# A change to a kernel

A Trainium2 kernel in raw Bass. Each change is traced through the code before it is run; then its result is given, and at the end why.

## The inputs

From the reference program:

~~~python
D_MODEL = 1024
BATCH = 1
SEQ = 256
DEPTH = 2
CHUNK = 64
Q_BLOCK = 128
MLA_HEADS = 8
MLA_NOPE = 64
MLA_ROPE = 32
MLA_V = 64
Q_LORA = 384
KV_LORA = 256
ROPE_THETA = 10000.0
SB_HEADS = 8
SB_DIM = 64
C_HEADS = 16
C_DIM = 64
LEFT_CHUNKS = 8
BAND = (LEFT_CHUNKS + 1) * CHUNK
REL_CLIP = 256
D_FF = -(-8 * D_MODEL // (3 * 256)) * 256
EVEN_IN = Q_LORA + KV_LORA + MLA_ROPE + 3 * SB_HEADS * SB_DIM
MIX_EVEN = MLA_HEADS * MLA_V + SB_HEADS * SB_DIM
MIX_ODD = C_HEADS * C_DIM
N_EVEN = (DEPTH + 1) // 2
N_ODD = DEPTH // 2
RMS_EPS = 1e-6
DEPTH_2 = 1
HEAD_DIM = 64
W_BR = D_MODEL // 2
N_BRANCH = 3
H_A = W_BR // HEAD_DIM
MOBA_BLOCK = 256
MOBA_TOPK = 3
MOBA_QCHUNK = 32
DIL_PAIRS = ((128, 1), (512, 4), (2048, 16))
N_DIL = len(DIL_PAIRS)
H_B = W_BR // HEAD_DIM
DIL_QCHUNK = 64
H_C = W_BR // HEAD_DIM
KV_C = 2
SWA_WINDOW = 128
N_BUCKETS = 32
REL_MAX_DIST = 2048
H_TOT = H_A + N_DIL * H_B + H_C
OFF_A = 0
OFF_B = H_A
OFF_C = H_A + N_DIL * H_B
EPS = 1e-6
def setup_inputs(seed=0):
    out = dict(first_inputs(seed))
    for name, value in second_inputs(seed + 1).items():
        if name != "x":
            out[name + "_2"] = value
    return out
def setup_inputs(seed=0):
    import zlib
    import numpy as np
    out = dict(_drawn_inputs(seed))
    spreads = {}
    factors = {'ev_g_cq': 8.0,
     'ev_g_ckv': 6.355,
     'od_rel_bias': 4.66,
     'ln_g_2': 8.0,
     'qk_g_2': 8.0,
     'sinks_2': 189.834,
     'rel_bias_2': 2.863}
    for name, (base, spread) in spreads.items():
        noise = np.random.default_rng([zlib.crc32(name.encode()), seed]).standard_normal(out[name].shape)
        drawn = base * np.exp(spread * noise) if base else spread * noise
        out[name] = __import__('jax').numpy.asarray(drawn.astype(out[name].dtype))
    for name, factor in factors.items():
        out[name] = (out[name] * factor).astype(out[name].dtype)
    return out
~~~

## The kernel

This version passes the check below. Parts that the changes do not touch are left out, as marked.

~~~python
import math
from contextlib import ExitStack
import numpy as np
import concourse.bass as bass
from concourse import mybir
P = 128
TB = 2
S = TB * P
D = 1024
KT = D // P
FF = 2816
FT = 256
NF = FF // FT
UNIT = 2048
RING = 3
HD = 64
MLA_QK = 96
BR = 512
# ... lines 19 to 22 left out
STICK_TOP = 30.0 * HD ** 0.5
# ... lines 24 to 30 left out
class Ordinals:
    def __init__(self):
# ... lines 33 to 35 left out
        self.pair = 0
# ... lines 37 to 43 left out
def build_program(nc, x, w_in0, g_cq, w_uq, g_ckv, w_ukv, w_out0, w_qkv, rel_band, w_out1, g_mix, g_ffn,
# ... lines 45 to 48 left out
    rel_rows = nc.dram_tensor("rel_rows", [40, REL], f32, kind="Internal").ap()
    ctx = ExitStack()
    with ctx:
        def sb(name, shape, dt=f32):
            return ctx.enter_context(nc.sbuf_tensor(name, shape, dt))
        def sem(name):
            return ctx.enter_context(nc.semaphore(name))
        h = sb("h", [P, TB, D])
        uT_hi = sb("uT_hi", [P, KT, S], f32r)
        uT_lo = sb("uT_lo", [P, KT, S], f32r)
        oT_hi = sb("oT_hi", [P, KT, S], f32r)
        oT_lo = sb("oT_lo", [P, KT, S], f32r)
        w_raw = sb("w_raw", [P, RING, UNIT])
        w_hi = sb("w_hi", [P, RING, UNIT], f32r)
        w_lo = sb("w_lo", [P, RING, UNIT], f32r)
        bias = sb("bias", [P, 4, 8, S])
        qkv = sb("qkv", [P, 3, TB, BR])
        qkT = sb("qkT", [P, 4, 512])
        logit = sb("logit", [P, 3, 2, 384])
        prT = sb("prT", [P, 2, 2, 384])
        heads = sb("heads", [P, TB, 40, HD])
        square = sb("square", [P, TB, BR])
        square_flat = square[:, :, :].rearrange("p b c -> p (b c)")
        ident = sb("ident", [P, P])
        m_chunk = sb("m_chunk", [P, S])
# ... lines 74 to 88 left out
        flat_bias = bias[:, :, :, :].rearrange("p a b c -> p (a b c)")
        flat_heads = heads[:, :, :, :].rearrange("p a b c -> p (a b c)")
        flat_qkv = qkv[:, :, :, :].rearrange("p a b c -> p (a b c)")
# ... lines 92 to 98 left out
        keeps = [flat_bias[:, 768 * i:768 * i + 768].rearrange("p (j c) -> p j c", j=2) for i in range(2)]
        sticks = [flat_bias[:, 768 * i:768 * i + 768].rearrange("p (j c) -> p j c", j=2) for i in (2, 3)]
        kT_mla = flat_bias[:, 4352:6400].rearrange("p (t c) -> p t c", t=4)
        k_rot = flat_bias[:, 6400:6464].rearrange("p (b c) -> p b c", b=TB)
        cq = flat_bias[:, 6528:7296].rearrange("p (b c) -> p b c", b=TB)
        ckv = flat_bias[:, 7296:7808].rearrange("p (b c) -> p b c", b=TB)
        q_mla = flat_heads[:, 0:1536].rearrange("p (b n c) -> p b n c", b=TB, c=MLA_QK)
        k_mla = flat_heads[:, 1536:3072].rearrange("p (b n c) -> p b n c", b=TB, c=MLA_QK)
        v_mla = flat_heads[:, 3072:4096].rearrange("p (b c) -> p b c", b=TB)
        swish = flat_bias[:, 2048:5120].rearrange("p (i b c) -> p i b c", i=3, b=TB)
        branch_out = flat_logit[:, 0:1024].rearrange("p (b c) -> p b c", b=TB)
        gain_rows = flat_logit[0:GAIN_ROWS, 0:P]
# ... lines 111 to 116 stand in the diff
        dist_m = flat_heads[0:40, 384:384 + REL]
        acc = [ctx.enter_context(nc.psum_tensor(f"acc{i}", [P, 512], f32)) for i in range(4)]
        pair_ps = ctx.enter_context(nc.psum_tensor("pair_ps", [P, 2, 512], f32))
        turn_ps = ctx.enter_context(nc.psum_tensor("turn_ps", [P, 2, 512], f32))
        qkT_ps, out_ps = acc[2], acc[3]
        turn_banks = [turn_ps[:, 0, :], turn_ps[:, 1, :]]
        pair_banks = [pair_ps[:, 0, :], pair_ps[:, 1, :]]
        acc_banks = [acc[0][:, :], acc[1][:, :]]
        stream_banks = {norm: acc_banks + pair_banks if norm in (FFN0, FFN1) else turn_banks + pair_banks
                        for norm in (MIX0, FFN0, MIX1, FFN1, LN2)}
# ... lines 127 to 156 left out
        logit_done = sem("logit_done")
        logit_read = sem("logit_read")
        max_done = sem("max_done")
        prob_done = sem("prob_done")
        keep_done = sem("keep_done")
        prT_done = sem("prT_done")
        prT_act = sem("prT_act")
        prT_dve = sem("prT_dve")
        normed = sem("normed")
# ... lines 166 to 171 stand in the diff
        gated = sem("gated")
        gate_exp = sem("gate_exp")
        tab_done = sem("tab_done")
        rel_ready = sem("rel_ready")
        rel_stored = sem("rel_stored")
        band_full = sem("band_full")
        band_ready = sem("band_ready")
        bias_full = [sem(f"bias_full{i}") for i in range(5)]
        comb_d = sem("comb_d")
# ... lines 181 to 188 left out
        def back(cols):
            return slice(S - cols.stop, S - cols.start)
        block = ctx.enter_context(nc.Block())
        @block.sync
        def _(sp):
# ... lines 194 to 201 left out
            def rows(w, kt0, nkt, cols):
                return w[kt0 * P:(kt0 + nkt) * P, cols].rearrange("(k p) c -> p k c", p=P)
            def view(nkt, width):
                return w_raw[:, n.slot, 0:nkt * width].rearrange("p (k c) -> p k c", k=nkt)
            def chunk_units(w, nkt, cols, width):
                for kt0 in range(0, nkt, 4):
                    m = min(4, nkt - kt0)
                    load([(view(m, width), rows(w, kt0, m, cols))])
            def proj_units(w, order=(0, 2, 4, 6)):
                for kt0 in order:
                    load([(view(2, D), rows(w, kt0, 2, slice(0, D)))])
            def step_units(layer, c):
                for kt0 in (0, 4):
                    v = view(4, 2 * FT)
                    load([(v[:, :, 0:FT], rows(w_gate[layer], kt0, 4, bass.ds(c * FT, FT))),
                          (v[:, :, FT:2 * FT], rows(w_up[layer], kt0, 4, bass.ds(c * FT, FT)))])
# ... lines 218 to 232 left out
            def head_units(w, q0, k_off, half):
                for kt0 in (0, 4):
                    v = view(4, 512)
                    load([(v[:, :, 256 * i:256 * i + 256],
                           rows(w, kt0, 4, bass.ds(q0 + k_off * i + 256 * half, 256))) for i in range(2)])
# ... lines 238 to 265 left out
            for c0 in (6656, 7936):
                chunk_units(w_in2, KT, slice(c0, c0 + 512), 512)
            for i in range(3):
                for half in range(2):
                    c0 = 8448 + D * i + 512 * half
                    chunk_units(w_in2, KT, slice(c0, c0 + 512), 512)
# ... lines 272 to 278 left out
        def _(pool):
# ... lines 280 to 288 left out
            def windows(rows, first, width, count):
                return bass.AP(rows.tensor, first, [[1, P], [width, count], [1, S]])
# ... lines 291 to 294 left out
            pool.tensor_tensor(band, band, m_chunk[:, :].unsqueeze(1).broadcast_to([P, 16, S]),
# ... lines 296 to 305 left out
        def _(pe):
            n = Ordinals()
            n.h, n.fresh = 0, None
            mm, transpose = nc.tensor.matmul, nc.tensor.transpose
# ... lines 310 to 313 left out
            def half_unit(o, x_hi, x_lo, kts, parts, blk, first, last):
                wh, wl = parts
                for k, kt in enumerate(kts):
                    if n.fresh is not None and blk == 0 and kt % 2 == 0:
                        pe.wait_ge(turned_lo, n.fresh + kt // 2 + 1)
                    xh, xl = x_hi[:, kt, tokens(blk)], x_lo[:, kt, tokens(blk)]
                    mm(o, xh, wh[:, k, :], start=first and k == 0, stop=False)
                    mm(o, xh, wl[:, k, :], start=False, stop=False)
                    done = mm(o, xl, wh[:, k, :], start=False, stop=last and k == len(kts) - 1)
# ... lines 323 to 325 left out
            def chunk_unit(x_hi, x_lo, kts, width, first, last, between=None):
                pe.wait_ge(lo_done, n.unit + 1)
                parts = unit_parts(len(kts), width)
                for blk in range(TB):
# ... lines 330 to 333 left out
                    done = half_unit(acc[blk][:, 0:width], x_hi, x_lo, kts, parts, blk, first, last)
                    if blk == 0 and last:
# ... lines 336 to 338 left out
                if last:
# ... lines 340 to 344 left out
            def proj_half(kts, blk, first, last, ahead=0):
# ... lines 346 to 349 left out
                for k, kt in enumerate(kts):
                    xh, xl = oT_hi[:, kt, tokens(blk)], oT_lo[:, kt, tokens(blk)]
                    for i, (xp, wp) in enumerate(((xh, wh), (xh, wl), (xl, wh))):
                        for half in range(2):
                            done = mm(acc[2 * blk + half][:, :], xp, wp[:, k, 512 * half:512 * half + 512],
                                      start=first and k == 0 and i == 0, stop=last and k == 1 and i == 2)
                if blk == 0 and last:
# ... lines 357 to 360 left out
            def proj_unit(kts, first, last):
                for blk in range(TB):
                    proj_half(kts, blk, first, last)
            def turn(tile, nkt, banks):
                for k in range(nkt):
                    for blk in range(TB):
                        c0 = (k % 2) * S + blk * P
                        done = transpose(banks[k // 2][:, c0:c0 + P], tile(k, blk), ident[:, :])
# ... lines 369 to 371 left out
            def turn_stream(norm):
                for blk in range(TB):
# ... lines 374 to 377 left out
                    for kt in range(KT):
                        c0 = (kt % 2) * S + blk * P
                        done = transpose(stream_banks[norm][kt // 2][:, c0:c0 + P], h[:, blk, P * kt:P * kt + P], ident[:, :])
# ... lines 381 to 385 left out
            def turn_pair(kind, t, banks=(0,)):
# ... lines 387 to 389 left out
            def turn_tokens(t, bank):
                for i in range(4):
                    src = qkv[:, i // 2, i % 2, P * (t % 4):P * (t % 4) + P]
                    done = transpose(bank[:, P * i:P * i + P], src, ident[:, :])
                done.then_inc(qkT_done, 1)
                n.turn = n.turn + 1
            def turn_heads(tile, t, bank):
                for i in range(4):
                    done = transpose(bank[0:MLA_QK, P * i:P * i + P], tile[:, i % 2, 2 * t + i // 2, :], ident[:, :])
                done.then_inc(qkT_done, 1)
                n.turn = n.turn + 1
            def logits(kind, t, pair0, turn0):
                pe.wait_ge(qkT_read, turn0 + (t + 1))
                since(pe, logit_read, pair0 + t)
                for j in range(2):
                    if kind == "mla":
                        q, k = [tile[0:MLA_QK, t, S * j:S * j + S] for tile in (qkT, kT_mla)]
                    else:
                        q, k = [qkT[HD * j:HD * j + HD, t % 4, S * i:S * i + S] for i in range(2)]
                    mm(pair_ps[:, j, 0:128], q[:, 0:128], k[:, 0:128], start=True, stop=True)
                    done = mm(pair_ps[:, j, 128:384], q[:, 128:256], k, start=True, stop=True)
                done.then_inc(logit_done, 1)
            def turn_probs(kind, t, pair0):
                if kind == "mla" or kind == "band":
                    pe.wait_ge(normed, pair0 + (t + 1) - 4)
                else:
                    pe.wait_ge(prob_done, pair0 + (t + 1))
                since(pe, prT_act, pair0 + t)
                since(pe, prT_dve, pair0 + t)
                for j in range(2):
                    for i in range(3):
                        done = transpose(turn_ps[:, j, P * i:P * i + P], logit[:, t % 3, j, P * i:P * i + P],
                                         ident[:, :])
                done.then_inc(prT_done, 1)
            def values(kind, t, pair0):
# ... lines 425 to 446 stand in the diff
                if lag <= s < 4 + lag:
                    turn_probs(kind, s - lag, pair0)
                if lag < s:
                    values(kind, s - lag - 1, pair0)
            def group_ready(qk, copied):
                pe.wait_ge(qk_ready, qk)
                pe.wait_ge(acc_read, copied)
# ... lines 454 to 460 stand in the diff
                    for k0 in (0, 4):
                        def between(blk, s=s):
                            if s == 0 and blk == 1:
                                group_ready(qk, copied)
# ... lines 465 to 470 stand in the diff
                        if s == 1:
                            turn_pair(kind, 3)
# ... lines 473 to 478 stand in the diff
                    for step in between[blk]:
                        step()
                chunk_unit(x_hi, x_lo, kts, width, first, last, run)
            def chunk_of(width, *between):
                for i, k0 in enumerate((0, 4)):
                    halves(uT_hi, uT_lo, range(k0, k0 + 4), width, k0 == 0, k0 == 4, between[2 * i:2 * i + 2])
            def output_piece(kt0, i, blk, halves=(0, 1), first=False, last=False):
                slot = (n.slot + i) % RING
                if blk == 0:
                    pe.wait_ge(lo_done, n.unit + (i + 1))
                wh, wl = [w[:, slot, :].rearrange("p (k c) -> p k c", k=2) for w in (w_hi, w_lo)]
                for k, kt in enumerate((kt0, kt0 + 1)):
                    xh, xl = oT_hi[:, kt, tokens(blk)], oT_lo[:, kt, tokens(blk)]
                    for j, (xp, wp) in enumerate(((xh, wh), (xh, wl), (xl, wh))):
                        for half in halves:
                            done = mm(acc[2 * blk + half][:, :], xp, wp[:, k, 512 * half:512 * half + 512],
                                      start=first and k == 0 and j == 0, stop=last and k == 1 and j == 2)
                return done
            def band_mixer():
                pair0, turn0, copied = n.pair, n.turn, 2 * n.chunk
                def turned(t, after):
                    def run():
                        pe.wait_ge(acc_read, copied + after)
# ... lines 502 to 508 left out
                def vals(t):
                    def run():
                        pe.wait_ge(acc_read, copied + (6 if t < 4 else 12))
# ... lines 512 to 526 left out
                pe.wait_ge(acc_read, copied + 12)
# ... lines 528 to 538 left out
                n.pair = pair0 + 8
                output_piece(4, 2, 1, (0,))
                pe.wait_ge(out_read, n.pair)
# ... lines 542 to 544 left out
                output_piece(6, 3, 0, last=True).then_inc(proj_done, 1)
                output_piece(6, 3, 1, last=True).then_inc(unit_used, 1)
                for _ in range(4):
                    n.next_unit()
            def first_mixer():
                def distances():
                    pe.wait_ge(consts, CONSTS)
                    pe.wait_ge(gains_set, 2)
                    mm(acc[2][0:40, 0:REL], tabT[:, :], onehot[:, :], start=True, stop=True).then_inc(tab_done, 1)
                def stick_turns(t0, copied):
                    def run():
                        pe.wait_ge(acc_read, copied)
# ... lines 557 to 596 left out
                def out_piece(i, blk, halves=(0, 1), first=False, last=False):
                    return output_piece(order[i], i, blk, halves, first, last)
# ... lines 599 to 618 left out
                logits("mla", 0, 4, 8)
# ... lines 620 to 622 left out
                logits("mla", 1, 4, 8)
# ... lines 624 to 626 left out
                turn_probs("mla", 0, 4)
                logits("mla", 2, 4, 8)
                out_piece(1, 1, (0,))
                values("mla", 0, 4)
                turn_probs("mla", 1, 4)
                logits("mla", 3, 4, 8)
                values("mla", 1, 4)
                turn_probs("mla", 2, 4)
                pe.wait_ge(out_read, 6)
                out_piece(2, 0)
                values("mla", 2, 4)
                turn_probs("mla", 3, 4)
                values("mla", 3, 4)
                n.pair = 8
# ... lines 641 to 644 left out
                out_piece(3, 0, last=True).then_inc(proj_done, 1)
                out_piece(3, 1, last=True).then_inc(unit_used, 1)
                for _ in range(4):
                    n.next_unit()
            def swiglu():
# ... lines 650 to 665 left out
                def down(c, first, last):
                    pe.wait_ge(turned_lo, b0 + c + 1)
                    proj_unit((0, 1), first, last)
# ... lines 669 to 685 left out
            transpose(acc[3][:, 0:GAIN_ROWS], gain_rows, ident[0:GAIN_ROWS, 0:GAIN_ROWS])
            transpose(acc[3][0:32, 64:104], tab, ident[0:40, 0:40]).then_inc(tables_T, 1)
# ... lines 688 to 691 left out
            turn_stream(MIX1)
            band_mixer()
            turn_stream(FFN1)
            swiglu()
            turn_stream(LN2)
            project((512, 512, 512))
            u0, c0, p0, t0 = n.unit, n.chunk, n.pair, n.turn
            with pe.Fori(0, 3) as g:
                n.unit, n.chunk, n.pair, n.turn = u0 + g * 6, c0 + g * 3, p0 + g * 4, t0 + g * 4
# ... lines 701 to 707 stand in the diff
                n.written += 1
                pe.wait_ge(u_ready, n.written)
                o = heads[:, :, HEAD0[i]:HEAD0[i] + 8, :].rearrange("p b n d -> p b (n d)")
                turn(lambda k, blk: o[:, blk, P * k:P * k + P], 4, turn_banks)
                for half in range(2):
                    if i or half:
                        chunk(uT_hi, uT_lo, KT, 512)
                    pe.wait_ge(turned_lo, n.bank)
                    if i == 2 and half == 1:
# ... lines 717 to 729 left out
        def _(act):
# ... lines 731 to 735 left out
            small = [(ident[:, :], identity),
# ... lines 737 to 742 left out
                     (gain_rows[QK_COL:QK_COL + 6, 0:HD], qk_g), (gain_rows[QK_COL:QK_COL + 6, HD:P], qk_g),
# ... lines 744 to 746 left out
            act.add_instruction(mybir.InstLoadActFuncSet(
                name=nc.get_next_instruction_name(), engine=mybir.EngineType.Activation,
                act_func_set_id=LN_EXP_TABLES, ins=[], outs=[]))
# ... lines 750 to 753 left out
            def round_unit(ahead=2, width=UNIT):
# ... lines 755 to 757 left out
                activation(w_hi[:, slot, 0:width], w_raw[:, slot, 0:width], ACT.Copy).then_inc(hi_done, 1)
            def raw_target(n, ahead):
                return n.raw_base + ((n.raw_local + ahead) // RING + 1) * 32
            def slot_step(width=UNIT, ahead_exists=True):
# ... lines 762 to 769 left out
            def split_banks(dst, kt0, nkt, banks, norm=None):
                for k0 in range(0, nkt, 2):
                    m = min(2, nkt - k0)
                    act.wait_ge(turned, n.bank + 1)
                    if norm is None:
                        done = activation(dst[:, kt0 + k0:kt0 + k0 + m, :].rearrange("p k t -> p (k t)"),
                                          banks[k0 // 2][:, 0:m * S], ACT.Copy)
                    else:
                        for k in range(k0, k0 + m):
                            c = GAIN_COL[norm] + k
                            done = activation(dst[:, kt0 + k, :], banks[k0 // 2][:, (k - k0) * S:(k - k0 + 1) * S],
                                              ACT.Copy, scale=gain_T[:, c:c + 1])
# ... lines 782 to 795 left out
            def stream_norm(norm, gains=None):
                gains = norm if gains is None else gains
                for blk in range(TB):
                    act.wait_ge(h_ready, n.h + blk + 1)
                    row_squares(norm, h, D, blk)
                    if blk == 0:
                        split_banks(uT_hi, 0, KT, stream_banks[gains], gains)
# ... lines 803 to 823 left out
            def plain(dst, width=512):
                return lambda blk: [(dst(blk), acc[blk][:, 0:width], ACT.Copy, scale_of(blk))]
            def copy_pair(kind, t, pair0, banks=(0,)):
                qkT_ps = qk_banks[banks[t % len(banks)]]
                act.wait_ge(qkT_done, n.turn + 1)
                if kind == "last":
                    activation(qkT[:, t, 0:S], qkT_ps[:, 0:S], ACT.Copy, scale=g_now[:, 0:1])
                    activation(qkT[:, t, S:2 * S], qkT_ps[:, S:2 * S], ACT.Copy,
                               scale=g_now[:, 1:2]).then_inc(qkT_read, 1)
                else:
                    activation(qkT[:, t, :], qkT_ps[:, :], ACT.Copy).then_inc(qkT_read, 1)
                n.turn = n.turn + 1
            def keep_odds(t):
                odds, keep = logit[:, t % 3, :, :], keeps[t % 2]
                act.wait_ge(logit_read, t + 1)
                link(activation(odds, odds, ACT.Exp, scale=HD ** -0.5))
# ... lines 840 to 842 left out
            def exponentiate(kind, t, pair0, head0):
                act.wait_ge(max_done, pair0 + (t + 1) - 4)
                pr = logit[:, t % 3, :, :]
                for blk in range(TB):
                    cols = key_cols(blk)[0]
                    for j in range(2):
                        head = slice(2 * (t % 4) + j, 2 * (t % 4) + j + 1)
                        done = activation(pr[:, j, cols], pr[:, j, cols], ACT.Exp,
                                          bias=negmax8[:, blk, head], accum_out=total8[:, blk, head])
                done.then_inc(prob_done, 1)
            def copy_probs(t, pair0):
                act.wait_ge(prT_done, pair0 + (t + 1))
                activation(prT[:, t % 2, 0, :], turn_ps[:, 0, 0:384], ACT.Copy).then_inc(prT_act, 1)
# ... lines 856 to 864 stand in the diff
                    copy_probs(s - 2, pair0)
            def project(chunks, prefetch=(UNIT,) * 6):
                s = 0
                later = None
                for done in chunks:
                    for _ in range(2):
                        slot_step(prefetch[s])
                        if later:
                            later()
# ... lines 874 to 885 stand in the diff
                        later()
# ... lines 887 to 899 stand in the diff
                n.pair = pair0 + 4
            def copy_part(blk, copies):
                copy_block(blk, copies)
                if blk == 1:
                    n.chunk = n.chunk + 1
            def heads_copy(half):
                def run(blk):
                    dst = qkv[:, 0:2, blk, 256 * half:256 * half + 256]
                    copy_part(blk, [(dst, acc[blk][:, :].rearrange("p (i c) -> p i c", i=2), ACT.Copy,
                                     scale_of(blk))])
                return run
            def v_copy(blk):
                copy_part(blk, [(qkv[:, 2, blk, :], acc[blk][:, :], ACT.Copy, scale_of(blk))])
            def turned_copy(dst, bank):
                act.wait_ge(qkT_done, n.turn + 1)
                activation(dst, bank[0:dst.shape[0], :], ACT.Copy).then_inc(qkT_read, 1)
                n.turn = n.turn + 1
            def band_mixer():
                pair0 = n.pair
# ... lines 919 to 924 left out
                def outs(t):
                    round_outputs(t, pair0, 0)
# ... lines 927 to 950 left out
                outs(0)
# ... lines 952 to 954 left out
                outs(1)
# ... lines 956 to 958 left out
                outs(2)
# ... lines 960 to 962 left out
                outs(3)
# ... lines 964 to 981 left out
                outs(4)
                probs(6)
                outs(5)
                probs(7)
                outs(6)
                outs(7)
                n.pair = pair0 + 8
                for _ in range(3):
                    slot_step()
            def first_mixer():
                def cq_copy(blk):
                    copy_part(blk, [(cq[:, blk, :], acc[blk][:, 0:384], ACT.Copy, scale_of(blk))])
                def ckv_copy(blk):
                    copy_part(blk, [(ckv[:, blk, :], acc[blk][:, 0:256], ACT.Copy, scale_of(blk)),
                                    (k_rot[:, blk, :], acc[blk][:, 256:288], ACT.Copy, scale_of(blk))])
                def uq_copy(i):
                    def run(blk):
                        copy_part(blk, [(q_mla[:, blk, 4 * i:4 * i + 4, :].rearrange("p n c -> p (n c)"),
                                         acc[blk][:, 0:384], ACT.Copy, scale_of(blk))])
                    return run
                def ukv_copy(i):
                    def run(blk):
                        src = acc[blk][:, :].rearrange("p (n c) -> p n c", c=128)
                        copy_part(blk, [(k_mla[:, blk, 4 * i:4 * i + 4, 0:HD], src[:, :, 0:HD], ACT.Copy, scale_of(blk)),
                                        (v_mla[:, blk, 256 * i:256 * i + 256].rearrange("p (n c) -> p n c", c=HD),
                                         src[:, :, HD:128], ACT.Copy, scale_of(blk))])
# ... lines 1008 to 1059 left out
                round_outputs(0, 0, 4)
# ... lines 1061 to 1065 left out
                round_outputs(1, 0, 4)
# ... lines 1067 to 1072 left out
                round_outputs(2, 0, 4)
# ... lines 1074 to 1079 left out
                round_outputs(3, 0, 4)
# ... lines 1081 to 1086 left out
                exponentiate("mla", 0, 4, 0)
                exponentiate("mla", 1, 4, 0)
                copy_probs(0, 4)
                exponentiate("mla", 2, 4, 0)
                round_outputs(0, 4, 0)
                copy_probs(1, 4)
                exponentiate("mla", 3, 4, 0)
                round_outputs(1, 4, 0)
                copy_probs(2, 4)
                round_outputs(2, 4, 0)
                copy_probs(3, 4)
                round_outputs(3, 4, 0)
                n.pair = 8
                for _ in range(3):
                    slot_step()
            def copy_qkv(i):
                def done():
                    if i < 2:
                        since(act, qkT_done, n.turn)
                    else:
                        since(act, out_done, n.used)
                    copy_chunk(plain(lambda blk: qkv[:, i, blk, :]))
                return done
            def head_norm(i):
                since(act, summed, n.sums)
                act.wait_ge(acc_read, n.chunk * 2)
                activation(square[:, :, :], qkv[:, i, :, :], ACT.Square).then_inc(squared, 1)
                n.squares = n.squares + 1
                n.sums = n.sums + 1
            def head_root():
                act.wait_ge(summed, n.sums)
                root_of(stat[:, 0, :], stat[:, 4, :], stat[:, 2, :], HD)
# ... lines 1119 to 1125 left out
            def window_kv():
                since(act, qkT_done, n.turn)
                since(act, out_done, n.used)
                def copies(blk):
                    def four(dst, c0):
                        return (dst.rearrange("p (g r d) -> p g r d", g=2, r=4),
                                acc[blk][:, c0:c0 + 128].rearrange("p (g d) -> p g d", g=2)
                                .unsqueeze(2).broadcast_to([P, 2, 4, HD]), ACT.Copy, scale_of(blk))
                    return [four(qkv[:, 1, blk, :], 0), four(qkv[:, 2, blk, :], 128)]
# ... lines 1135 to 1138 left out
            def swiglu():
# ... lines 1140 to 1148 left out
                def split_hidden(c):
                    act.wait_ge(turned, b0 + c + 1)
                    activation(oT_hi[:, 0:2, :].rearrange("p k t -> p (k t)"), turn_ps[:, 0, :], ACT.Copy)\
# ... lines 1152 to 1179 left out
            activation(gain_T[:, :], acc[3][:, 0:GAIN_ROWS], ACT.Copy).then_inc(gains_set, 1)
            activation(tabT[:, :], acc[3][0:32, 64:104], ACT.Copy).then_inc(gains_set, 1)
# ... lines 1182 to 1186 left out
            for group, row in enumerate((0, 2, 2, 2, 4)):
                done = activation(g_col[:, 2 * group:2 * group + 2], gain_T[:, QK_COL + row:QK_COL + row + 2], ACT.Copy)
# ... lines 1189 to 1207 left out
            n.used = n.pair
            project([copy_and_norm(0), copy_and_norm(1), copy_qkv(2)])
            u0, c0, p0, t0, local0, base0 = n.unit, n.chunk, n.pair, n.turn, n.raw_local, n.raw_base
            own0, s0, q0, r0 = own[0], n.sums, n.squares, n.roots
            with act.Fori(0, 3) as g:
                n.unit, n.chunk, n.pair, n.turn = u0 + g * 6, c0 + g * 3, p0 + g * 4, t0 + g * 4
# ... lines 1214 to 1216 left out
                project_and_attend([copy_and_norm(0), copy_and_norm(1), copy_qkv(2)], "last", g * 8, g * 2)
            n.unit, n.chunk, n.pair, n.turn = u0 + 18, c0 + 9, p0 + 12, t0 + 12
# ... lines 1219 to 1225 left out
            def swish_gate(i):
                def done():
                    if i == 0:
                        act.wait_ge(max_done, 24)
                        act.wait_ge(summed, n.sums)
                    since(act, swish_done, i)
                    copy_chunk(lambda blk: [(square[:, blk, :], acc[blk][:, :], ACT.Exp, scale_of(blk, -1)),
                                            (swish[:, i, blk, :], acc[blk][:, :], ACT.Copy, scale_of(blk))])
                    sigmoid()
                return done
            def factors(i, lo, hi):
                def run():
                    act.wait_ge(comb_d, i + 1)
                    activation(comb[:, lo:hi, :, :], comb[:, lo:hi, :, :], ACT.Exp).then_inc(comb_a, 1)
                return run
            def gate_exponentials(step):
                since(act, swish_done, 3) if step == 0 else act.wait_ge(gated, step)
                copy_chunk(lambda blk: [(square[:, blk, :], acc[blk][:, :], ACT.Exp, scale_of(blk, -1))])
# ... lines 1244 to 1250 stand in the diff
                    split_banks(oT_hi, 4 * (i % 2), 4, turn_banks)
                for half in range(2):
                    step = 2 * i + half
                    if step:
                        for _ in range(2):
                            slot_step()
                        gate_exponentials(step)
                    if step == 1:
                        factors(1, 5, 7)()
# ... lines 1260 to 1262 left out
                    copy_chunk(lambda blk: [(branch_out[:, blk, :], acc[blk][:, :], ACT.Copy, 1.0)])
# ... lines 1264 to 1268 left out
        def _(dve):
# ... lines 1270 to 1277 left out
            def split_unit(ahead=2, width=UNIT):
# ... lines 1279 to 1282 left out
            def slot_step(width=UNIT, ahead_exists=True):
# ... lines 1284 to 1286 left out
            def split_banks(hi, lo, kt0, nkt, banks, norm=None):
                for k0 in range(0, nkt, 2):
                    m = min(2, nkt - k0)
                    dve.wait_ge(turned_hi, n.bank + 1)
                    if norm is None:
                        a, b = [t[:, kt0 + k0:kt0 + k0 + m, :].rearrange("p k t -> p (k t)") for t in (lo, hi)]
                        done = v.tensor_tensor(a, banks[k0 // 2][:, 0:m * S], b.bitcast(f32), ALU.subtract)
                    else:
                        for k in range(k0, k0 + m):
                            c = GAIN_COL[norm] + k
                            done = v.scalar_tensor_tensor(
                                lo[:, kt0 + k, :], banks[k0 // 2][:, (k - k0) * S:(k - k0 + 1) * S],
                                gain_T[:, c:c + 1], hi[:, kt0 + k, :].bitcast(f32), ALU.mult, ALU.subtract)
# ... lines 1300 to 1308 left out
            def row_scales(norm, width, times=None):
# ... lines 1310 to 1313 left out
                if times is not None:
# ... lines 1315 to 1340 left out
            def maxima(kind, t, pair0, head0, bias_of):
                pr = logit[:, t % 3, :, :]
                dve.wait_ge(logit_done, pair0 + (t + 1))
                since(dve, prT_done, pair0 + max(t - 2, 0))
                scale = (MLA_QK if kind == "mla" else HD) ** -0.5
                for blk in range(TB):
                    cols, mask_cols = key_cols(blk)
                    done = v.scalar_tensor_tensor(pr[:, :, cols][:, :, ::-1], pair_ps[:, :, cols][:, :, ::-1], scale,
# ... lines 1349 to 1351 left out
                for blk in range(TB):
                    done = v.tensor_reduce(negmax8[:, blk, 2 * (t % 4):2 * (t % 4) + 2], pr[:, :, key_cols(blk)[0]],
                                           op=ALU.max, axis=AX.X, negate=True)
                done.then_inc(max_done, 1)
            def stick_odds(t):
                pr = logit[:, t % 3, :, :]
                dve.wait_ge(logit_done, t + 1)
                since(dve, prT_done, t - 2)
                for blk in range(TB):
                    cols, mask_cols = key_cols(blk)
                    done = v.scalar_tensor_tensor(pr[:, :, cols], pair_ps[:, :, cols], STICK_TOP,
# ... lines 1363 to 1374 left out
            def stick_weights(t):
                pr = logit[:, t % 3, :, :]
                v.tensor_tensor(pr, pr, sticks[t % 2], ALU.mult).then_inc(prob_done, 1)
            def copy_probs(t, pair0):
                dve.wait_ge(prT_done, pair0 + (t + 1))
                v.tensor_copy(prT[:, t % 2, 1, :], turn_ps[:, 1, 0:384]).then_inc(prT_dve, 1)
            def normalise(t, pair0):
                dve.wait_ge(prob_done, pair0 + (t + 1))
                link(v.reciprocal(rtotal[:, t % 2, :, :], total8[:, :, 2 * (t % 4):2 * (t % 4) + 2]))
                for blk in range(TB):
                    for j in range(2):
                        pr = logit[:, t % 3, j, key_cols(blk)[0]]
                        done = v.tensor_scalar_mul(pr, pr, rtotal[:, t % 2, blk, j:j + 1])
                done.then_inc(normed, 1)
            def outputs(t, pair0, kt0):
                dve.wait_ge(out_hi, pair0 + (t + 1))
# ... lines 1391 to 1398 stand in the diff
                    v.tensor_copy(total[:, :, bass.ds(head0, 8)], total8[:, :, :])
            def attention_step(kind, s, pair0, head0, bias_of):
                if s < 4:
# ... lines 1402 to 1409 stand in the diff
                    return bias[:, 2 + t // 4, 2 * (t % 4):2 * (t % 4) + 2, back(cols)]
                def tops(t):
                    maxima("band", t, pair0, None, table)
                def norm(t):
                    normalise(t, pair0)
                def probs(t):
                    copy_probs(t, pair0)
                def outs(t):
                    outputs(t, pair0, 0)
# ... lines 1419 to 1434 left out
                outs(0)
                probs(2)
                slot_step()
                outs(1)
                probs(3)
                outs(2)
                slot_step()
                outs(3)
# ... lines 1443 to 1456 left out
                outs(4)
                probs(6)
                outs(5)
                probs(7)
                outs(6)
                outs(7)
                n.pair = pair0 + 8
# ... lines 1464 to 1466 left out
            def project(done, prefetch=(UNIT,) * 6, after_unit={}):
                for s in range(6):
                    slot_step(prefetch[s])
                    if s in after_unit:
                        after_unit[s]()
                    if s in done:
                        done[s]()
            def project_and_attend(units, kind, head0=0, bias_of=None, done={}, prefetch=(UNIT,) * 6, after_unit={}):
                for s in range(6):
                    if s < units:
                        slot_step(prefetch[s])
# ... lines 1478 to 1483 stand in the diff
            def head_sums():
                n.squares = n.squares + 1
                dve.wait_ge(squared, n.squares)
                n.sums = n.sums + 1
                v.tensor_reduce(stat[:, 0, :], square[:, :, :].rearrange("p b (n d) -> p (b n) d", d=HD),
                                op=ALU.add, axis=AX.X).then_inc(summed, 1)
            def head_norm(i):
                def run():
                    dve.wait_ge(summed, n.sums)
                    sharpen(stat[:, 0, :], stat[:, 1, :], stat[:, 2, :], stat[:, 3, :], HD)
                    q = qkv[:, i, :, :].rearrange("p b (n d) -> p (b n) d", d=HD)
                    v.tensor_tensor(q, q, stat[:, 2, :].unsqueeze(2).broadcast_to([P, 16, HD]), ALU.mult)\
                        .then_inc(qk_ready, 1)
                    n.qk = n.qk + 1
                    dve.wait_ge(qk_ready, n.qk)
                return run
            n.sums, n.qk = 0, 0
# ... lines 1501 to 1506 left out
            def first_mixer():
                def key_turns():
                    x = k_rot[:, :, :].unsqueeze(2)
                    def out(t):
                        for blk in range(TB):
                            done = v.tensor_tensor(k_mla[:, blk, :, HD:MLA_QK], x[:, blk, :, :].broadcast_to([P, 8, 32]),
# ... lines 1513 to 1515 left out
                def query_turns():
                    dve.wait_ge(acc_read, 14)
                    x = q_mla[:, :, :, HD:MLA_QK]
# ... lines 1519 to 1566 left out
                maxima("mla", 0, 4, 0, mask)
                maxima("mla", 1, 4, 0, mask)
                normalise(0, 4)
                maxima("mla", 2, 4, 0, mask)
# ... lines 1571 to 1573 left out
                maxima("mla", 3, 4, 0, mask)
# ... lines 1575 to 1582 left out
                n.pair = 8
                for _ in range(3):
                    slot_step()
                n.qk = 1
# ... lines 1587 to 1653 left out
            u0, p0, own0, s0, q0, r0, k0 = n.unit, n.pair, own[0], n.sums, n.squares, n.roots, n.qk
            with dve.Fori(0, 3) as g:
                n.unit, n.pair, own[0] = u0 + g * 6, p0 + g * 4, own0 + g * 8
                n.sums, n.squares, n.roots, n.qk = s0 + g * 2, q0 + g * 2, r0 + g * 2, k0 + g * 2
                def table_g(t, cols):
                    return flat_bias[:, bass.ds(g * 2048 + (2 * t * S), 2 * S)]\
                        .rearrange("p (j c) -> p j c", j=2)[:, :, back(cols)]
                project_and_attend(6, "last", g * 8, table_g, {1: head_sums, 3: head_sums},
                                   after_unit={2: head_norm(0), 4: head_norm(1)})
            n.unit, n.pair, own[0] = u0 + 18, p0 + 12, own0 + 24
            n.sums, n.squares, n.roots, n.qk = s0 + 6, q0 + 6, r0 + 6, k0 + 6
            def swish_gate(i):
                n.exps += 1
                dve.wait_ge(gate_exp, n.exps)
                v.tensor_tensor(swish[:, i, :, :], swish[:, i, :, :], square[:, :, :], ALU.mult)\
                    .then_inc(swish_done, 1)
# ... lines 1670 to 1672 left out
            project_and_attend(6, "last", 24, table(3), {1: head_sums, 3: lambda: swish_gate(0), 5: window_keys},
                               prefetch=(UNIT, UNIT, 1024, 1024, UNIT, UNIT), after_unit={2: head_norm(0)})
# ... lines 1675 to 1680 left out
            def eight(group):
                return heads[:, :, 8 * group:8 * group + 8, :]
            def scaled(group, factor):
                link(v.tensor_tensor(eight(group), eight(group), factor.unsqueeze(3).broadcast_to([P, TB, 8, HD]),
# ... lines 1685 to 1729 left out
            project_and_attend(6, "last", 32, table(0), {
                0: full_over_total, 1: lambda: swish_gate(1), 2: first_gate, 3: lambda: swish_gate(2),
# ... lines 1732 to 1760 left out
def shape_constants():
    f = np.float32
    p, j = np.arange(P)[:, None], np.arange(S)[None, :]
# ... lines 1764 to 1766 left out
    ang = (np.arange(S, dtype=f)[:, None] * inv_freq[None, :]).astype(f)
# ... lines 1768 to 1781 left out
def kernel(**inputs):
# ... lines 1783 to 1796 left out
    aps = {k: nc.dram_tensor(f"in_{k}", a.shape, mybir.dt.from_np(a.dtype), kind="ExternalInput").ap()
           for k, a in arrays.items()}
    out = nc.dram_tensor("out_y", (1, S, D), mybir.dt.float32, kind="ExternalOutput").ap()
# ... lines 1800 to 1802 left out
~~~

## The check

Each version is built for the chip and then run in the instruction-level simulator with its race detector on. The run must end, and the outputs must be finite and agree with the reference within bounds. A version can fail by a data race, a semaphore race, a deadlock, NaN or inf, wrong values, a read of memory that it has not written, or a refusal by the build. The simulator fills memory that was never written with NaN and refuses most reads of bytes that still belong to an earlier tile.

## Change 1, to the kernel above

~~~diff
--- before.py
+++ after.py
@@ -111,6 +111,8 @@
         tab = flat_logit[0:40, P:P + 32]
         rot_t = flat_heads[:, 4096:4608].rearrange("p (b n c) -> p b n c", b=TB, c=32)
         m_strict = flat_heads[:, 4608:4864]
+        head_outs = [heads[:, i, 32:36, :].rearrange("p n d -> p (n d)") for i in range(2)]
+        window_outs = [flat_bias[:, 5120 + S * i:5120 + S * i + S] for i in range(2)]
         ones = flat_heads[:, 4864:5120]
         onehot = flat_heads[0:32, 1792:1792 + REL]
         rel_f = flat_heads[0:40, 0:REL]
@@ -166,6 +168,8 @@
         out_done = sem("out_done")
         out_hi = sem("out_hi")
         out_read = sem("out_read")
+        out_copied = sem("out_copied")
+        out_turned = sem("out_turned")
         proj_done = sem("proj_done")
         eps_set = sem("eps_set")
         swish_done = sem("swish_done")
@@ -425,22 +429,19 @@
                 pe.wait_ge(prT_act, pair0 + (t + 1))
                 pe.wait_ge(prT_dve, pair0 + (t + 1))
                 since(pe, out_read, pair0 + t)
-                for j in range(2):
-                    c0 = P * (t % 4) + HD * j
-                    v0, v1 = [(v_mla[:, blk, c0:c0 + HD] if kind == "mla" else qkv[:, 2, blk, c0:c0 + HD])
-                              for blk in range(TB)]
-                    pr = prT[:, t % 2, j, :]
-                    if kind != "last":
-                        o = out_ps[HD * j:HD * j + HD, 0:S]
-                        mm(o[:, 0:128], v0, pr[:, 0:128], start=True, stop=True)
-                        mm(o[:, 128:256], v0, pr[:, 128:256], start=True, stop=False)
-                        done = mm(o[:, 128:256], v1, pr[:, 256:384], start=False, stop=True)
-                        continue
-                    o0, o1 = out_ps[:, HD * j:HD * j + HD], out_ps[:, P + HD * j:P + HD * j + HD]
-                    mm(o0, pr[:, 0:128], v0, start=True, stop=True)
-                    mm(o1, pr[:, 128:256], v0, start=True, stop=False)
-                    done = mm(o1, pr[:, 256:384], v1, start=False, stop=True)
+                for blk in range(TB):
+                    for j in range(2):
+                        c0 = P * (t % 4) + HD * j
+                        v = v_mla[:, blk, c0:c0 + HD] if kind == "mla" else qkv[:, 2, blk, c0:c0 + HD]
+                        done = mm(out_ps[HD * j:HD * j + HD, P * blk:S], v,
+                                  prT[:, t % 2, j, S * blk:S * blk + S - P * blk],
+                                  start=blk == 0, stop=blk == 1, skip_group_check=True)
                 done.then_inc(out_done, 1)
+            def turn_outputs(t, pair0, outs):
+                pe.wait_ge(out_copied, pair0 + (t + 1) - 16)
+                for blk in range(TB):
+                    done = transpose(out_ps[:, S + P * blk:S + P * blk + P], outs[t % 2][:, P * blk:P * blk + P], ident[:, :])
+                done.then_inc(out_turned, 1)
             def attention_step(kind, s, pair0, turn0, lag=1):
                 if s < 4:
                     logits(kind, s, pair0, turn0)
@@ -454,7 +455,7 @@
             def project(widths):
                 for width in widths:
                     chunk(uT_hi, uT_lo, KT, width)
-            def project_and_attend(widths, kind, qk, copied):
+            def project_and_attend(widths, kind, qk, copied, outs=head_outs):
                 pair0, turn0 = n.pair, n.turn
                 s = 0
                 for width in widths:
@@ -465,6 +466,8 @@
                                 turn_pair(kind, 0)
                             if s == 1:
                                 turn_pair(kind, 1 + blk)
+                            if s >= 3 and blk == 1:
+                                turn_outputs(s - 3, pair0, outs)
                             if s == 5 and blk == 1:
                                 attention_step(kind, 5, pair0, turn0)
                         chunk_unit(uT_hi, uT_lo, range(k0, k0 + 4), width, k0 == 0, k0 == 4, between)
@@ -473,6 +476,7 @@
                         if s < 5:
                             attention_step(kind, s, pair0, turn0)
                         s += 1
+                turn_outputs(3, pair0, outs)
                 n.pair = pair0 + 4
             def halves(x_hi, x_lo, kts, width, first, last, between):
                 def run(blk):
@@ -701,7 +705,7 @@
                 project_and_attend((512, 512, 512), "last", g * 2 + 3, g * 6 + 36)
             n.unit, n.chunk, n.pair, n.turn = u0 + 18, c0 + 9, p0 + 12, t0 + 12
             project_and_attend((512, 512, 256), "last", 9, 54)
-            project_and_attend((512, 512, 512), "last", 11, 60)
+            project_and_attend((512, 512, 512), "last", 11, 60, window_outs)
             def merged_tile(kt0):
                 return lambda k, blk: merged[:, blk, P * (kt0 + k):P * (kt0 + k) + P]
             for i in range(3):
@@ -856,9 +860,7 @@
             def round_outputs(t, pair0, kt0):
                 act.wait_ge(out_done, pair0 + (t + 1))
                 activation(oT_hi[:, kt0 + t, :], out_ps[:, 0:S], ACT.Copy).then_inc(out_hi, 1)
-            def attention_step(kind, s, pair0, head0, kt0=None):
-                if kt0 is not None and 3 <= s:
-                    round_outputs(s - 3, pair0, kt0)
+            def attention_step(kind, s, pair0, head0):
                 if 1 <= s < 5:
                     exponentiate(kind, s - 1, pair0, head0)
                 if 2 <= s:
@@ -874,12 +876,17 @@
                         later = None
                         s += 1
                     later = done()
-            def project_and_attend(chunks, kind, head0=0, gains=None, prefetch=(UNIT,) * 6, after={}, kt0=None):
+            def project_and_attend(chunks, kind, head0=0, gains=None, prefetch=(UNIT,) * 6, after={}, outs=head_outs):
                 pair0 = n.pair
+                def copy_outputs(t):
+                    act.wait_ge(out_done, pair0 + (t + 1))
+                    activation(outs[t % 2], out_ps[:, 0:S], ACT.Copy).then_inc(out_copied, 1)
                 if kind == "last":
                     link(activation(g_now[:, :], g_col[:, bass.ds(gains, 2)], ACT.Copy))
                 later = None
                 for s in range(6):
+                    if 3 <= s:
+                        copy_outputs(s - 3)
                     if s < 2 * len(chunks):
                         slot_step(prefetch[s])
                     if later:
@@ -887,13 +894,14 @@
                     later = None
                     for t in ((0,), (1, 2))[s] if s < 2 else ():
                         copy_pair(kind, t, pair0)
-                    attention_step(kind, s, pair0, head0, kt0)
+                    attention_step(kind, s, pair0, head0)
                     if s == 1:
                         copy_pair(kind, 3, pair0)
                     if s % 2 and s < 2 * len(chunks) - 1:
                         later = chunks[s // 2]()
                     if s in after:
                         after[s]()
+                copy_outputs(3)
                 later = chunks[-1]()
                 if later:
                     later()
@@ -1244,7 +1252,7 @@
                 sigmoid()
             project_and_attend([copy_and_norm(0), swish_gate(0), window_kv], "last", 24, 6,
                                prefetch=(UNIT, UNIT, 1024, 1024, UNIT, UNIT))
-            project_and_attend([swish_gate(1), swish_gate(2), lambda: gate_exponentials(0)], "last", 32, 8,
+            project_and_attend([swish_gate(1), swish_gate(2), lambda: gate_exponentials(0)], "last", 32, 8, outs=window_outs,
                                after={3: factors(0, 1, 4), 5: lambda: split_banks(oT_hi, 0, 4, turn_banks)})
             for i in range(3):
                 if i:
@@ -1391,8 +1399,8 @@
                 v.tensor_tensor(oT_lo[:, kt0 + t, :], out_ps[:, 0:S],
                                 oT_hi[:, kt0 + t, :].bitcast(f32), ALU.subtract).then_inc(out_read, 1)
             def token_outputs(t, pair0, head0):
-                dve.wait_ge(out_done, pair0 + (t + 1))
-                o = out_ps[:, 0:S].rearrange("p (b n d) -> p b n d", b=TB, n=2)
+                dve.wait_ge(out_turned, pair0 + (t + 1) - 16)
+                o = out_ps[:, S:2 * S].rearrange("p (b n d) -> p b n d", b=TB, n=2)
                 v.tensor_scalar_mul(heads[:, :, bass.ds(head0 + 2 * t, 2), :], o, 1.0).then_inc(out_read, 1)
                 if t == 3:
                     v.tensor_copy(negmax[:, :, bass.ds(head0, 8)], negmax8[:, :, :])
@@ -1402,8 +1410,6 @@
                     maxima(kind, s, pair0, head0, bias_of)
                 if 1 <= s < 5:
                     copy_probs(s - 1, pair0)
-                if kind == "last" and 2 <= s:
-                    token_outputs(s - 2, pair0, head0)
             def band_mixer():
                 pair0 = n.pair
                 def table(t, cols):
@@ -1478,6 +1484,10 @@
                     if s in after_unit:
                         after_unit[s]()
                     attention_step(kind, s, n.pair, head0, bias_of)
+                    if 3 <= s:
+                        token_outputs(s - 3, n.pair, head0)
+                    if s == 5:
+                        token_outputs(3, n.pair, head0)
                     if s in done:
                         done[s]()
                 n.pair = n.pair + 4
~~~

### Trace

1. Hunks in order.
 - Views: `head_outs[i]` = heads[:, i, 32:36, :], 256 fp32 columns; `window_outs[i]` = flat_bias 5120:5376 and 5376:5632.
 - Semaphores `out_copied`, `out_turned` added.
 - PE `values`: one form for all kinds, four matmuls into `out_ps` (acc[3]) columns 0:256; new `turn_outputs` transposes into columns 256:512.
 - PE `project_and_attend`: `turn_outputs(s - 3)` inside units 3 to 5, `turn_outputs(3)` after the loop; last call gets `window_outs`.
 - ACT: `kt0` path dropped; `copy_outputs(s - 3)` at the head of steps 3 to 5, `copy_outputs(3)` after the loop; last call gets `window_outs`.
 - DVE: `token_outputs` waits `out_turned`, reads columns 256:512, and moves from steps 2..5 to steps 3, 4, 5, 5.

2. Values. For blk 0: output columns 0:256, `prT` 0:256, v0, start. For blk 1: output 128:256, `prT` 256:384, v1, no start. The logits layout is 0:128 = q0·k0, 128:256 = q1·k0, 256:384 = q1·k1, so the products are the right ones. Each output is [64 head dims, tokens], as the removed `kind != "last"` branch had it. The contraction is 128 partitions and the moving width is 256 or 128, both legal.

3. Do the two open groups (j = 0 and j = 1) clear each other? The Trainium skill's PSUM page gives the zero region as bank × written quadrants; j = 0 writes partitions 0-63, j = 1 writes 64-127. They are disjoint. blk 1 lands on bits set by blk 0 in its own quadrants and accumulates. A start also clears bits over columns 256:512, but not data, and nothing accumulates there. Closed by `out_ps[HD * j:HD * j + HD, P * blk:S]`.

4. Transposed layout. `outs[t % 2][:, P*blk:...]` is [128 = (j,d), 128 tokens]; its transpose is [tokens, (j,d)] at column 256 + 128·blk. DVE reads "p (b n d)" over 256:512. The layouts match. PE reads SBUF, ACT writes SBUF, and DVE takes one PSUM input, so the operands are legal.

5. Counter bases. The pair counter is 8 after the first mixer (`n.pair = 8`) and 16 after the band (`n.pair = pair0 + 8`). The new semaphores count only "last" pairs, so `pair0 + (t + 1) - 16` is 1 for the first pair, 13 for the group at pair0 = 28, and 17..20 for the final group at pair0 = 32. ACT increments `out_copied` once per pair, also in the Fori. The counts are right.

6. Buffer lifetimes. Groups with head0 0, 8, 16, 24 leave heads 32:36 unused by their outputs. Flat columns 2048:2304 and 4608:4864 held `k_mla` and `m_strict` data of the first mixer, dead by this stage. For head0 = 32, DVE writes heads 32.. only after `out_turned` ≥ 17, which follows every transpose that read `head_outs`. `window_outs` begins at 5120, where `swish` (2048:5120) ends, and lies below table 3 (6144 up); table 2 was last read in g = 2. Whether a view on left-out lines 92 to 98 overlaps 5120:5632 is not visible.

7. Ordinary group, schedule. PE `values(0)` is at the end of unit 2, `values(1)` of unit 3, `values(2)` of unit 4, and `values(3)` inside unit 5.
 - ACT step 3 starts with `copy_outputs(0)`, needing out_done pair0+1 (PE unit 2). PE `turn_outputs(0)` in unit 3 then passes. DVE step 3 does `maxima(3)` and `copy_probs(2)`, both fed by PE work preceding `values(1)`, then `token_outputs(0)`, which releases `values(1)` through `out_read`.
 - Step 4 repeats this with t = 1. `turn_probs(3)` precedes `values(2)`, so DVE `copy_probs(3)` and then `token_outputs(1)` are not held by it.
 - Step 5: ACT `copy_outputs(2)`, PE `turn_outputs(2)`, DVE `token_outputs(2)`, PE `values(3)`. `values(3)` also needs prT_act pair0+4, given by ACT `attention_step` 5. Then ACT `copy_outputs(3)`, PE `turn_outputs(3)`, DVE `token_outputs(3)`. No cycle when nothing sits between on ACT.

8. Reuse of bank acc[3]. ACT reads 0:256 after out_done; PE transposes only after out_copied; DVE reads after out_turned; the next `values` waits `out_read`. The accesses form one chain, so no two engines meet in the bank. `outs[t % 2]` is rewritten at t+2 only after out_done t+3, which follows out_read t+2 and so the transpose of t. Closed.

9. Does anything sit between step 5 and `copy_outputs(3)` on ACT? Inside the loop: `if s in after: after[s]()`. After the loop: `copy_outputs(3)`. For the final call `after={3: factors(0, 1, 4), 5: lambda: split_banks(oT_hi, 0, 4, turn_banks)}`. So at s = 5 ACT runs `split_banks` first, whose first instruction is `act.wait_ge(turned, n.bank + 1)`.

10. Who raises `turned` for that wait? The banks are `turn_banks`, filled by PE `turn(lambda k, blk: o[:, blk, ...], 4, turn_banks)`, in `for i in range(3)` after `project_and_attend((512, 512, 512), "last", 11, 60, window_outs)` has returned. Could an earlier `turned` satisfy it? The earlier turns, among them those of the streams and the hidden splits, are each consumed by their own ACT wait; this split must take the i = 0 turn, since for i = 0 the ACT loop body, whose call for the branch turn stands under `if i:`, calls no `split_banks`. The increment line inside `turn` is left out, but `split_banks` reading those banks correctly in the passing code requires it to come from that turn.

11. What precedes that turn on PE now? `turn_outputs(3, pair0, outs)`, whose wait is `pe.wait_ge(out_copied, pair0 + (t + 1) - 16)` = 32 + 4 - 16 = 20. The 20th increment is made by ACT's `copy_outputs(3)` of the same call, which stands behind `split_banks`. ACT waits for `turned` from PE's later turn; PE waits for `out_copied` 20 from ACT's later copy. Each engine's wait stands in its own queue ahead of the instruction that would release the other, and no third engine increments either. Before the change PE reached the turn with no wait on ACT past `copy_probs(3)`, so the hook was harmless.

12. DVE in this state: `token_outputs(3)` waits out_turned 20, which also never comes, so `u_ready` is not raised by later DVE work either. The first four groups pass no `after[5]`: the group before has only `prefetch`, and the loop call prints no `after`. They run through.

13. Weighing. Numerics, bank sharing, counters and buffers close in steps 2 to 8, except for unseen aliases of flat_bias 5120:5632. The cycle of steps 9 to 11 holds on every schedule: ACT stuck in `split_banks` at `turned`, PE stuck at `out_copied` ≥ 20. The forecast is a deadlock in the final attention group.

Verdict before the run: it deadlocks (chance of passing: 3 in 100).

### Result

The version deadlocked.

~~~text
DeadlockException: Deadlock detected!
simulate(): machine quiescent with 38 timeline(s) still parked — deadlock:
  core 0 I-3478: parked on SemWait { wait: SyncWait { sync_type: semaphore, id: 141, ant_name: Some("out_copied"), wait_mode: sem_ge_imm, wait_value: Some(20), wait_reg: None }, receive_overhead_ns: 29 }
  core 0 I-356: parked on SemWait { wait: SyncWait { sync_type: semaphore, id: 111, ant_name: Some("lo_done"), wait_mode: sem_ge_imm, wait_value: Some(139), wait_reg: None }, receive_overhead_ns: 0 }
  core 0 I-5186: parked on SemWait { wait: SyncWait { sync_type: semaphore, id: 115, ant_name: Some("turned"), wait_mode: sem_ge_imm, wait_value: Some(46), wait_reg: None }, receive_overhead_ns: 8 }
[cut]
~~~

## Trying a fix

Steps 9 to 11 found this. The printed `out_copied` 20 is PE's `turn_outputs(3)` wait; `turned` 46 matches ACT's `split_banks` hook. The `lo_done` 139 waiter likely follows; the list is cut. `copy_outputs(3)` must precede `after[5]`, keeping the hook before `chunks[-1]()`.

~~~diff
--- before.py
+++ after.py
@@ -900,7 +900,8 @@
                     if s % 2 and s < 2 * len(chunks) - 1:
                         later = chunks[s // 2]()
+                    if s == 5:
+                        copy_outputs(3)
                     if s in after:
                         after[s]()
-                copy_outputs(3)
                 later = chunks[-1]()
                 if later:
~~~

ACT now raises `out_copied` to 20 before its hook waits on `turned`. The copy needs `values(3)`, whose inputs come from ACT step 5 and DVE's `token_outputs(2)`, both earlier. PE can then transpose, DVE finish and the i = 0 turn follow. Counts and space are unchanged. The remaining risk is a hidden alias of `window_outs` or a wait in a left-out DVE hook, neither suggested by printed lines. Chance of passing: 83 in 100.

The patched version passed the check.

The run confirms that `copy_outputs(3)` ahead of `after[5]` breaks the cycle, and it shows no clash over `window_outs`; the patched version was not run on a chip. The patch cures the fault and keeps every part of the change. It gives up nothing, since the split could never pass ahead of the last copy: the turn that it waits for stands behind `turn_outputs(3)` on PE. The try is wrong on one point: `values(3)` takes no input from `token_outputs(2)`, which only frees the bank through `out_read`; the half of `prT` that DVE writes comes from its `copy_probs(3)` in step 4. The pass bears out that the `lo_done` waiter only followed, since the patch moves nothing but the copy; which wait held it up rests on left-out lines.

## Why change 1 failed

The deciding rule comes from the code: each engine passes its waits in program order, so a wait may not stand ahead of the instruction that another engine needs before it can release that wait. A chip would hang too; the Trainium skill's page on debugging hangs lists an unsatisfiable set of semaphore waits as a usual cause.

The trace in hindsight. The forecast was right, and by the real cause. Steps 9 to 11 decided it, and the count of 20 in step 11 matches the message. Step 10 inferred which turn feeds `turned`, since the increment inside `turn` is left out; the parked wait on that name and the passing run support it. Step 12's remark on `u_ready` also rests on left-out lines. Step 6 left open whether a view aliases flat_bias 5120:5632; the patched version keeps those views and passes, so the check finds no fault there. No second fault showed.

To carry over. When a change adds a wait on one engine for a step of another, check every wait that the other engine passes before that step, those in hooks such as `after[5]` included, for one that can be released only by work behind the new wait, directly or through a third engine.
